# Expert outputs accumulated into the residual in DRAM by scatter-add, with a shorter final norm and a reordered end of routing

A Trainium2 kernel in raw Bass, reviewed for correctness before it was run.

## The reference

~~~python
import jax, jax.numpy as jnp
from jax import lax
import numpy as np
D_MODEL = 1024
BATCH = 1
SEQ = 1024
DEPTH = 1
D_MIX = D_MODEL
SB_HEADS = 8
SB_HEAD_DIM = 64
SB_WIDTH = SB_HEADS * SB_HEAD_DIM
GLA_HEADS = 4
GLA_DK = 64
GLA_DV = 128
GLA_KW = GLA_HEADS * GLA_DK
GLA_VW = GLA_HEADS * GLA_DV
GLA_GATE_RANK = 16
GLA_GATE_TAU = 16.0
GLA_CHUNK = 64
Q_BLOCK = 128
D_IN = 3 * SB_WIDTH + 2 * GLA_KW + 2 * GLA_VW + GLA_GATE_RANK
N_GROUPS = 4
EXPERTS_PER_GROUP = 8
N_EXPERTS = N_GROUPS * EXPERTS_PER_GROUP
TOP_K = 2
D_FF_EXPERT = 512
MOE_BLOCK = 128
RMS_EPS = 1e-6
kernel_name = "hymba_stickbreak_gla_hiermoe"
def rmsnorm(x, g):
    xf = x.astype(jnp.float32)
    inv = lax.rsqrt(jnp.mean(xf * xf, axis=-1, keepdims=True) + RMS_EPS)
    return (xf * inv).astype(x.dtype) * g
def stick_breaking_attention(q, k, v):
    B, H, S, Dh = q.shape
    nb = S // Q_BLOCK
    scale = Dh ** -0.5
    key_pos = jnp.arange(S)
    qb = q.reshape(B, H, nb, Q_BLOCK, Dh).transpose(2, 0, 1, 3, 4)
    def block(args):
        i, q_i = args
        q_pos = i * Q_BLOCK + jnp.arange(Q_BLOCK)
        z = jnp.einsum('bhqd,bhkd->bhqk', q_i, k).astype(jnp.float32) * scale
        mask = key_pos[None, :] < q_pos[:, None]
        log_beta = jax.nn.log_sigmoid(z)
        log_one_minus = jnp.where(mask, jax.nn.log_sigmoid(-z), 0.0)
        later = lax.cumsum(log_one_minus, axis=3, reverse=True) - log_one_minus
        weights = jnp.where(mask, jnp.exp(log_beta + later), 0.0)
        return jnp.einsum('bhqk,bhkd->bhqd', weights.astype(v.dtype), v)
    out = lax.map(block, (jnp.arange(nb), qb))
    return out.transpose(1, 2, 0, 3, 4).reshape(B, H, S, Dh)
def gla_chunked(q, k, v, log_a):
    B, H, S, Dk = q.shape
    Dv = v.shape[-1]
    nc = S // GLA_CHUNK
    def to_chunks(t):
        return t.astype(jnp.float32).reshape(B, H, nc, GLA_CHUNK, t.shape[-1]).transpose(2, 0, 1, 3, 4)
    causal = jnp.tril(jnp.ones((GLA_CHUNK, GLA_CHUNK), dtype=bool))
    def step(state, inp):
        q_c, k_c, v_c, g_c = inp
        b = jnp.cumsum(g_c, axis=2)
        o_inter = jnp.einsum('bhtk,bhkv->bhtv', q_c * jnp.exp(b), state)
        diff = b[:, :, :, None, :] - b[:, :, None, :, :]
        decay = jnp.where(causal[:, :, None], jnp.exp(jnp.minimum(diff, 0.0)), 0.0)
        scores = jnp.einsum('bhtk,bhsk,bhtsk->bhts', q_c, k_c, decay)
        o_intra = jnp.einsum('bhts,bhsv->bhtv', scores, v_c)
        b_last = b[:, :, -1:, :]
        k_dec = k_c * jnp.exp(b_last - b)
        state = jnp.exp(b_last)[:, :, 0, :, None] * state + jnp.einsum('bhsk,bhsv->bhkv', k_dec, v_c)
        return state, o_inter + o_intra
    state0 = jnp.zeros((B, H, Dk, Dv), jnp.float32)
    _, out = lax.scan(step, state0, (to_chunks(q), to_chunks(k), to_chunks(v), to_chunks(log_a)))
    return out.transpose(1, 2, 0, 3, 4).reshape(B, H, S, Dv).astype(v.dtype)
def hybrid_mixer(h, w_in, gla_gate_w2, gla_gate_b, gla_norm_g, w_out):
    B, S, _ = h.shape
    proj = h @ w_in
    sizes = (SB_WIDTH, SB_WIDTH, SB_WIDTH, GLA_KW, GLA_KW, GLA_VW, GLA_VW, GLA_GATE_RANK)
    points = [int(p) for p in np.cumsum(sizes)[:-1]]
    sb_q, sb_k, sb_v, g_q, g_k, g_v, g_r, g_lr = jnp.split(proj, points, axis=-1)
    def heads(t, n):
        return t.reshape(B, S, n, -1).transpose(0, 2, 1, 3)
    o_sb = stick_breaking_attention(heads(sb_q, SB_HEADS), heads(sb_k, SB_HEADS), heads(sb_v, SB_HEADS))
    o_sb = o_sb.transpose(0, 2, 1, 3).reshape(B, S, SB_WIDTH)
    log_a = jax.nn.log_sigmoid((g_lr @ gla_gate_w2 + gla_gate_b).astype(jnp.float32)) / GLA_GATE_TAU
    o_gla = gla_chunked(heads(g_q * (GLA_DK ** -0.5), GLA_HEADS), heads(g_k, GLA_HEADS),
                        heads(g_v, GLA_HEADS), heads(log_a, GLA_HEADS))
    o_gla = rmsnorm(o_gla.transpose(0, 2, 1, 3), gla_norm_g.reshape(GLA_HEADS, GLA_DV))
    o_gla = o_gla.reshape(B, S, GLA_VW) * jax.nn.silu(g_r)
    return jnp.concatenate([o_sb, o_gla], axis=-1) @ w_out
def hierarchical_moe(h, w_group, b_group, w_expert, b_expert, exp_w_gate, exp_w_up, exp_w_down):
    B, S, D = h.shape
    T = B * S
    xt = h.reshape(T, D)
    tok = jnp.arange(T)
    group_logits = (xt @ w_group).astype(jnp.float32) + b_group
    group_prob = jax.nn.softmax(group_logits, axis=-1)
    g_idx = jnp.argmax(group_logits, axis=-1)
    g_p = group_prob[tok, g_idx][:, None]
    exp_logits = ((xt @ w_expert).astype(jnp.float32) + b_expert).reshape(T, N_GROUPS, EXPERTS_PER_GROUP)
    sel = exp_logits[tok, g_idx]
    top_w, top_i = lax.top_k(jax.nn.softmax(sel, axis=-1), TOP_K)
    top_w = top_w / jnp.sum(top_w, axis=-1, keepdims=True)
    gate = g_p * top_w
    expert_id = g_idx[:, None] * EXPERTS_PER_GROUP + top_i
    N = T * TOP_K
    e_flat = expert_id.reshape(N)
    tok_flat = jnp.repeat(jnp.arange(T, dtype=jnp.int32), TOP_K)
    gate_flat = gate.reshape(N)
    order = jnp.argsort(e_flat)
    e_sorted = e_flat[order]
    counts = jnp.bincount(e_flat, length=N_EXPERTS)
    starts = jnp.cumsum(counts) - counts
    padded = (counts + MOE_BLOCK - 1) // MOE_BLOCK * MOE_BLOCK
    padded_ends = jnp.cumsum(padded)
    padded_starts = padded_ends - padded
    dest = padded_starts[e_sorted] + (jnp.arange(N) - starts[e_sorted])
    n_slots = N + N_EXPERTS * MOE_BLOCK
    n_blocks = n_slots // MOE_BLOCK
    slot_tok = jnp.full((n_slots,), T, jnp.int32).at[dest].set(tok_flat[order])
    slot_gate = jnp.zeros((n_slots,), jnp.float32).at[dest].set(gate_flat[order])
    block_start = jnp.arange(n_blocks) * MOE_BLOCK
    block_expert = jnp.minimum(jnp.searchsorted(padded_ends, block_start, side='right'), N_EXPERTS - 1)
    x_pad = jnp.concatenate([xt, jnp.zeros((1, D), xt.dtype)], axis=0)
    xb = x_pad[slot_tok].reshape(n_blocks, MOE_BLOCK, D)
    def expert_block(args):
        e, x_blk = args
        hidden = jax.nn.silu(x_blk @ exp_w_gate[e]) * (x_blk @ exp_w_up[e])
        return hidden @ exp_w_down[e]
    yb = lax.map(expert_block, (block_expert, xb))
    y = yb.reshape(n_slots, D) * slot_gate[:, None].astype(yb.dtype)
    out = jnp.zeros((T + 1, D), y.dtype).at[slot_tok].add(y)[:T]
    return out.reshape(B, S, D)
def setup_inputs(seed: int = 0) -> dict:
    key = jax.random.key(seed)
    ks = jax.random.split(key, 16)
    f32 = jnp.float32
    nrm = lambda k, shape, s: jax.random.normal(k, shape, f32) * s
    return {
        "x": nrm(ks[0], (BATCH, SEQ, D_MODEL), 1.0),
        "ln1_g": 1.0 + nrm(ks[1], (DEPTH, D_MODEL), 0.02),
        "w_in": nrm(ks[2], (DEPTH, D_MODEL, D_IN), D_MODEL ** -0.5),
        "gla_gate_w2": nrm(ks[3], (DEPTH, GLA_GATE_RANK, GLA_KW), GLA_GATE_RANK ** -0.5),
        "gla_gate_b": nrm(ks[4], (DEPTH, GLA_KW), 0.1),
        "gla_norm_g": 1.0 + nrm(ks[5], (DEPTH, GLA_VW), 0.02),
        "w_out": nrm(ks[6], (DEPTH, D_MIX, D_MODEL), D_MIX ** -0.5),
        "ln2_g": 1.0 + nrm(ks[7], (DEPTH, D_MODEL), 0.02),
        "w_group": nrm(ks[8], (DEPTH, D_MODEL, N_GROUPS), D_MODEL ** -0.5),
        "b_group": nrm(ks[9], (DEPTH, N_GROUPS), 0.01),
        "w_expert": nrm(ks[10], (DEPTH, D_MODEL, N_EXPERTS), D_MODEL ** -0.5),
        "b_expert": nrm(ks[11], (DEPTH, N_EXPERTS), 0.01),
        "exp_w_gate": nrm(ks[12], (DEPTH, N_EXPERTS, D_MODEL, D_FF_EXPERT), D_MODEL ** -0.5),
        "exp_w_up": nrm(ks[13], (DEPTH, N_EXPERTS, D_MODEL, D_FF_EXPERT), D_MODEL ** -0.5),
        "exp_w_down": nrm(ks[14], (DEPTH, N_EXPERTS, D_FF_EXPERT, D_MODEL), D_FF_EXPERT ** -0.5),
        "ln_f_g": 1.0 + nrm(ks[15], (D_MODEL,), 0.02),
    }
def reference(x, ln1_g, w_in, gla_gate_w2, gla_gate_b, gla_norm_g, w_out, ln2_g,
              w_group, b_group, w_expert, b_expert, exp_w_gate, exp_w_up, exp_w_down, ln_f_g):
    for l in range(DEPTH):
        h = rmsnorm(x, ln1_g[l])
        x = x + hybrid_mixer(h, w_in[l], gla_gate_w2[l], gla_gate_b[l], gla_norm_g[l], w_out[l])
        h = rmsnorm(x, ln2_g[l])
        x = x + hierarchical_moe(h, w_group[l], b_group[l], w_expert[l], b_expert[l],
                                 exp_w_gate[l], exp_w_up[l], exp_w_down[l])
    return rmsnorm(x, ln_f_g)
_drawn_inputs = setup_inputs
def setup_inputs(seed=0):
    import zlib
    import numpy as np
    out = dict(_drawn_inputs(seed))
    spreads = {}
    factors = {'gla_norm_g': 3.27, 'b_group': 17.548, 'b_expert': 11.849, 'ln_f_g': 8.171, 'ln2_g': 3.125}
    for name, (base, spread) in spreads.items():
        noise = np.random.default_rng([zlib.crc32(name.encode()), seed]).standard_normal(out[name].shape)
        drawn = base * np.exp(spread * noise) if base else spread * noise
        out[name] = __import__('jax').numpy.asarray(drawn.astype(out[name].dtype))
    for name, factor in factors.items():
        out[name] = (out[name] * factor).astype(out[name].dtype)
    return out
~~~

## The kernel before

This version passed the check below.

Parts that the change does not touch are left out, as marked.

~~~python
from contextlib import ExitStack
import numpy as np
import concourse.bass as bass
from concourse import mybir
F32 = mybir.dt.float32
F32R = mybir.dt.float32r
I32 = mybir.dt.int32
U32 = mybir.dt.uint32
ALU = mybir.AluOpType
ACT = mybir.ActivationFunctionType
X = mybir.AxisListType.X
P = 128
T = 1024
D = 1024
NT = T // P
KD = D // P
HALF = 512
NH = T // HALF
SB_HEADS, SB_DIM = 8, 64
SB_PAIRS = SB_HEADS // 2
SB_W = SB_HEADS * SB_DIM
GLA_HEADS, DK, DV = 4, 64, 128
GLA_PAIRS = GLA_HEADS // 2
KW, VW = GLA_HEADS * DK, GLA_HEADS * DV
RANK = 16
TAU = 16.0
D_IN = 3 * SB_W + 2 * KW + 2 * VW + RANK
COL_SB_Q, COL_SB_K, COL_SB_V = 0, SB_W, 2 * SB_W
COL_G_Q = 3 * SB_W
COL_G_K = COL_G_Q + KW
COL_G_V = COL_G_K + KW
COL_G_R = COL_G_V + VW
COL_LR = D_IN - P
TILE_COLS = [x * P + col for x in range(SB_PAIRS) for col in (COL_SB_Q, COL_SB_K, COL_SB_V)]
TILE_COLS += [COL_G_Q, COL_G_K, COL_LR, COL_G_V, COL_G_V + P, COL_G_R, COL_G_R + P]
TILE_COLS += [COL_G_Q + P, COL_G_K + P, COL_G_V + 2 * P, COL_G_V + 3 * P, COL_G_R + 2 * P, COL_G_R + 3 * P]
GLA_FIRST = 3 * SB_PAIRS + 3
LEVELS = 7
GROUPS, PER_GROUP = 4, 8
EXPERTS = GROUPS * PER_GROUP
LOGITS = GROUPS + EXPERTS
FF = 512
KF = FF // P
CAP = 96
MAX_BLOCKS = EXPERTS + 2 * T // (CAP + 1)
MAX_HALVES = (MAX_BLOCKS + 1) // 2
EPS = 1e-6
SCALE = SB_DIM ** -0.5
INVALID = 4096
STRIDE = CAP * -(-T // CAP)
SLOT_ROWS = EXPERTS * (STRIDE + CAP)
LISTS = EXPERTS + 2 * MAX_HALVES + 2
class Chain:
    def __init__(self, eng, sem):
        self.eng, self.sem, self.at, self.n = eng, sem, 0, 0
    def mark(self, ins):
        ins.then_inc(self.sem, 1)
        self.n += 1
    def join(self):
        self.eng.wait_ge(self.sem, self.at + self.n)
    def step(self, ins):
        self.mark(ins)
        self.join()
    def enter(self, i, per):
        base = self.at + self.n
        self.at, self.n = base + i * per, 0
        return base
    def leave(self, base, per, times):
        assert self.n == per, (self.n, per)
        self.at, self.n = base + per * times, 0
# ... lines 71 to 73 left out
def _build(nc, ctx, a):
    def sb(name, shape, dt=F32, c=ctx):
        return c.enter_context(nc.sbuf_tensor(name, shape, dt))
    front_sems, passing = [], [True]
    def sem(name, c=None):
        handle = nc.alloc_semaphore(name=name)
        if passing[0]:
            front_sems.append(handle)
        return handle
    def retire():
        nc.clear_and_free_semaphores(front_sems)
    def dram(name, shape):
        return nc.dram_tensor(name, shape, F32)
    ps = ctx.enter_context(nc.psum_tensor("ps", [P, 8, HALF], F32))
    h2_dram = dram("h2_dram", [T, D])
    y2_dram = dram("y2_dram", [2 * T, D])
    x1_dram = dram("x1_dram", [T, D])
    slots = nc.dram_tensor("slots", [SLOT_ROWS, 4], F32)
    ident = sb("ident", [P, P])
    ones = sb("ones", [P, P])
    eps_t = sb("eps_t", [P, 1])
    chain_v = sem("chain_v")
    chain_g = sem("chain_g")
    chain_a = sem("chain_a")
    made = sem("made")
    front_sems.clear()
    V = Chain(nc.vector, chain_v)
    G = Chain(nc.gpsimd, chain_g)
    A = Chain(nc.scalar, chain_a)
    k = dict(nc=nc, sb=sb, sem=sem, ps=ps, a=a, ident=ident, ones=ones, eps_t=eps_t, V=V, G=G, A=A,
             h2_dram=h2_dram, y2_dram=y2_dram, x1_dram=x1_dram, slots=slots)
    with nc.Block() as block:
        @block.gpsimd
        def _(pool):
            G.step(pool.memset(ident[:], 0.0))
            pool.affine_select(out=ident[:], in_=ident[:], compare_op=ALU.not_equal, fill=1.0, base=0,
                               pattern=[[-1, P]], channel_multiplier=1).then_inc(made, 1)
            pool.memset(ones[:], 1.0).then_inc(made, 1)
            pool.memset(eps_t[:], EPS).then_inc(made, 1)
            pool.wait_ge(made, 3)
    with ExitStack() as c0:
# ... lines 115 to 117 left out
        wo_in = [nc.alloc_semaphore(name=f"wo_in{n}") for n in range(KD)]
        wohi, wolo = (nc.alloc_semaphore(name=n) for n in ("o_wohi", "o_wolo"))
# ... lines 120 to 125 left out
        with ExitStack() as front:
# ... lines 127 to 138 left out
            router = (sb("wr", [P, KD, LOGITS], F32, c0), sb("rb", [P, LOGITS], F32, c0), sb("g2c", [P, KD], F32, c0),
                      nc.alloc_semaphore(name="router_in"))
# ... lines 141 to 149 left out
        with ExitStack() as c:
            combine(k, c, cat, pieces, x1_in, gf, gf_in)
def bank(k, i, n=HALF, p=P):
    return k["ps"][0:p, i, 0:n]
def norm_and_turn(k, c, h_hi, h_lo, xn, w):
# ... lines 155 to 169 left out
    BANK_Q = 6
    with nc.Block() as block:
        @block.sync
        def _(sp):
            for t in range(NT):
                sp.dma_start(xt[:, t, :], a["x"][0, t * P:(t + 1) * P, :]).then_inc(x_in[t], 16)
            with nc.allow_non_contiguous_dma(reason="a thousand gains, features to partitions"):
                sp.dma_start(g1[:], a["ln1_g"][0].rearrange("(k p) -> p k", p=P)).then_inc(g_in, 16)
        @block.gpsimd
        def _(pool):
            for j, col in enumerate((COL_SB_Q, COL_SB_K, COL_SB_V)):
                for t in range(2 if j == 0 else NT):
                    pool.wait_ge(x_in[t], 16)
                pool.dma_start(w_raw[:, j], a["w_in"][0, :, col:col + P].rearrange("(k p) c -> p k c", p=P))\
                    .then_inc(w_first[j], 16)
        @block.scalar
        def _(act):
            A.step(act.activation(spare[:], ones[:, 0:1], ACT.Sqrt))
            for t in range(NT):
                act.wait_ge(x_in[t], 16)
                A.step(act.activation(squares[:], xt[:, t, :], ACT.Square, accum_out=ss[:, t:t + 1]))
                if t % per == per - 1:
                    part = slice(t + 1 - per, t + 1)
                    act.activation(rms[:, part], ss[:, part], ACT.Sqrt, bias=k["eps_t"][:], scale=1.0 / D).then_inc(rms_done, 1)
                if t == per - 1:
                    act.wait_ge(w_first[0], 16)
# ... lines 196 to 202 left out
        def _(dve):
            def normalize(hf):
                part = slice(hf * per, (hf + 1) * per)
                dve.wait_ge(rms_done, hf + 1)
                V.step(dve.reciprocal(inv[:, part], rms[:, part]))
                for t in range(hf * per, (hf + 1) * per):
                    dve.tensor_scalar(xn[:, t, :], xt[:, t, :], inv[:, t:t + 1], None, ALU.mult).then_inc(xn_done, 1)
            def take_lo(n):
                hf, kd = groups[n]
                cols = slice(hf * HALF, (hf + 1) * HALF)
                dve.wait_ge(hi_done, n + 1)
                dve.scalar_tensor_tensor(h_lo[:, kd, cols], bank(k, n % 4), g1[:, kd:kd + 1],
                                         h_hi[:, kd, cols].bitcast(F32), ALU.mult,
                                         ALU.subtract).then_inc(lo_done, 1)
            normalize(0)
            dve.wait_ge(whi_done, 1)
            dve.tensor_tensor(w_lo[:, 0], w_raw[:, 0], w_hi[:, 0].bitcast(F32), ALU.subtract).then_inc(wlo_done, 1)
            dve.wait_ge(g_in, 16)
            for n in range(KD):
# ... lines 222 to 261 left out
def stick_breaking(k, c, h_hi, h_lo, cat, w):
# ... lines 263 to 276 left out
    BANK_TURN, BANK_O, BANK_P = 4, 6, 7
    order = (*range(1, NT, 2), *range(NT - 2, -1, -2))
    STEPS = SB_PAIRS * NT
    TILES = GLA_FIRST + 2
# ... lines 281 to 567 left out
def linear_attention(k, c, h_hi, h_lo, cat, w, wo, router):
# ... lines 569 to 591 left out
    STEPS = GLA_PAIRS * LEVELS
    first = GLA_FIRST
    V0, R0, Q1, K1, V1, R1 = first, first + 2, first + 4, first + 5, first + 6, first + 8
    LAST = first + 10
# ... lines 596 to 610 left out
    with nc.Block() as block:
# ... lines 612 to 1024 left out
        def _(pe):
# ... lines 1026 to 1118 left out
            def outputs(p):
# ... lines 1120 to 1134 left out
                mm.then_inc(o_ready, 1)
            def sums(p, h):
                pe.wait_ge(gated, 2 * p + 2)
                pe.wait_ge(sq_done, 2 * p + h + 1)
                src = e[:, h] if p else norm_place(0, h)
                for hf in range(2):
                    mm = pe.matmul(sum_banks(p, h)[:, hf, :], ones[:], src[:, hf * HALF:(hf + 1) * HALF], start=True, stop=True)
                mm.then_inc(summed, 1)
            def mix_first_half(t, at):
                pe.wait_ge(catlo, t + 1)
# ... lines 1145 to 1151 left out
            for n in range(4):
                pr, hf = divmod(n, 2)
                pe.matmul(bank(k, n), w2[:, pr * P:(pr + 1) * P], low[:, hf * HALF:(hf + 1) * HALF],
                          start=True, stop=True).then_inc(u_done, 1)
            for n in range(5):
                project(n)
# ... lines 1158 to 1196 left out
            mix_first_half(1, 2)
def expert_tiles(k, c, cat, raw, high, lower):
    sb, sem, a = k["sb"], k["sem"], k["a"]
    w, parts = {}, {}
# ... lines 1201 to 1215 left out
def gather_rows(pool, k, x_g, who, gathered, j):
    pool.indirect_dma_start(x_g[0:CAP, j, :], None, k["h2_dram"][:, :],
                            bass.IndirectOffsetOnAxis(ap=who[j][0:CAP, 0:1], axis=0),
                            bounds_check=T - 1, oob_is_err=False).then_inc(gathered[j], 16)
def mix_and_route(k, c, out_c, cat, cat_parts, tiles, wo, router, retire):
    nc, sb, sem, ps, a, ident, ones, V, G = (k[n] for n in ("nc", "sb", "sem", "ps", "a", "ident", "ones", "V", "G"))
    MB = LISTS
# ... lines 1223 to 1237 left out
    JX = -(-T // CAP) - 1
    batches = ((0, 6), (6, 8))
    NB = max(t1 - t0 for t0, t1 in batches)
# ... lines 1241 to 1274 left out
    MADE = 9
    def over(ap, shape):
        return ap.unsqueeze(len(ap.shape)).to_broadcast(shape)
    def mix_bank(t, hf):
        return hf + (2 * (t % 2) if t else 4)
    def x1(t):
        return cat[:, :, t * P:(t + 1) * P]
    def pieces(ap):
        return ap.rearrange("p (a n) -> p a n", n=P)
    with nc.Block(no_gpsimd_drain=True) as block:
        @block.sync
        def _(sp):
            for t in range(2):
                sp.dma_start(x[:, t], a["x"][0, t * P:(t + 1) * P, :]).then_inc(x_in[t], 16)
            sp.dma_start(g2[:], a["ln2_g"][0:1].partition_broadcast(P).rearrange("p o n -> p (o n)")).then_inc(small, 16)
            sp.wait_ge(blank_made, 1)
            sp.dma_start(k["slots"].rearrange("(p r) n -> p (r n)", p=P), blank).then_inc(blanked, 16)
            for n, (tile, dram_, landed) in enumerate((weights["g"], weights["u"])):
                sp.wait_ge(wolo, 4 * n + 4)
# ... lines 1294 to 1296 left out
            for t in range(NT):
                sp.wait_ge(x1_done, t + 1)
                if t + 2 < NT:
                    sp.dma_start(x[:, t % 2], a["x"][0, (t + 2) * P:(t + 3) * P, :]).then_inc(x_in[t % 2], 16)
                sp.dma_start(pieces(k["x1_dram"][t * P:(t + 1) * P, :]), x1(t)).then_inc(x1_out, 16)
                sp.wait_ge(h2_done, t + 1)
                sp.dma_start(k["h2_dram"][t * P:(t + 1) * P, :], h2[:, t % 2]).then_inc(h2_out[t % 2], 16)
            sp.wait_ge(x1_out, 16 * NT)
            sp.wait_ge(turned, 2 * NT)
# ... lines 1306 to 1315 left out
        def _(pool):
            iota = dict(allow_small_or_imprecise_dtypes=True)
            pool.memset(blank, INVALID).then_inc(blank_made, 1)
            pool.iota(iota4[:], [[-1, GROUPS]], base=GROUPS, channel_multiplier=0, **iota).then_inc(made, 1)
            pool.iota(iota8[:], [[-1, PER_GROUP]], base=PER_GROUP, channel_multiplier=0, **iota).then_inc(made, 1)
            pool.iota(iota_e[:], [[1, EXPERTS]], base=0, channel_multiplier=0, **iota).then_inc(made, 1)
            pool.iota(iota_n[:], [[CAP, JX]], base=CAP, channel_multiplier=0, **iota).then_inc(made, 1)
            pool.iota(part0[:], [[0, 1]], base=0, channel_multiplier=1, **iota).then_inc(made, 1)
            pool.iota(part1[:], [[0, 1]], base=1, channel_multiplier=1, **iota).then_inc(made, 1)
            pool.iota(odd[:], [[2, MAX_HALVES - EXPERTS // 2]], base=1, channel_multiplier=0, **iota).then_inc(made, 1)
            pool.affine_select(out=before[:], in_=ones[:], compare_op=ALU.is_gt, fill=0.0, base=0,
                               pattern=[[1, P]], channel_multiplier=-1).then_inc(made, 1)
            G.step(pool.memset(rows[:], 0.0))
            for c_ in range(2):
                for n in range(2):
                    ins = pool.iota(rows[:, :, c_, n], [[P, NT]], base=T * c_ * n, channel_multiplier=1, **iota)
            ins.then_inc(made, 1)
            pool.wait_ge(made, MADE)
            pool.wait_ge(blanked, 16)
            for j in range(2):
                for landed in (scattered[j], more_in[j]):
                    pool.dma_start(nothing[:], k["slots"][SLOT_ROWS - 1:SLOT_ROWS, :]).then_inc(landed, 16)
                    pool.wait_ge(landed, 16)
            for n, (t0, t1) in enumerate(batches):
                pool.wait_ge(slot_done, n + 1)
                for t in range(t0, t1):
                    for c_ in range(2):
                        pool.indirect_dma_start(k["slots"][:, :],
                                                bass.IndirectOffsetOnAxis(ap=slot[:, c_, t:t + 1], axis=0),
                                                rows[:, t, c_, :], None, bounds_check=SLOT_ROWS - 1,
                                                oob_is_err=False).then_inc(listed, 16)
            pool.wait_ge(x1_done, NT)
            for j in range(2):
# ... lines 1349 to 1356 left out
        def _(act):
# ... lines 1358 to 1369 left out
            for t in range(-1, NT):
                if t + 1 < NT:
                    if t >= 1:
                        act.wait_ge(mm_done, t)
                    part = slice(SB_PAIRS if t < 1 else 0, KD)
                    act.activation(cat_hi[:, (t + 1) % 2, part], cat[:, part, (t + 1) * P:(t + 2) * P], ACT.Copy).then_inc(cathi, 1)
                if t >= 0:
                    j = t % 2
                    act.wait_ge(x1_done, t + 1)
                    if t >= 1:
                        act.wait_ge(ss_done, t)
                    act.activation(pieces(sq[:]), x1(t), ACT.Square, accum_out=ss[:, j:j + 1]).then_inc(ss_done, 1)
                    act.wait_ge(ss_done, t + 1)
                    if t >= 2:
# ... lines 1384 to 1396 left out
        def _(dve):
            tt, ts, red = dve.tensor_tensor, dve.tensor_scalar, dve.tensor_reduce
            def choose(n):
# ... lines 1400 to 1414 left out
                V.step(red(gmax_, gl, X, ALU.max))
                tt(t4_, gl, over(gmax_, S4), ALU.subtract).then_inc(need_exp, 1)
                first_of(og_, gl, gmax_, iota4[:], S4, t4b_)
                V.step(tt(t32_, el, og_.unsqueeze(2).to_broadcast([P, m, PER_GROUP, GROUPS]), ALU.mult))
# ... lines 1419 to 1422 left out
                V.step(red(smax2_, sel2_, X, ALU.max))
                tt(less_, smax2_, smax_, ALU.subtract).then_inc(need_exp, 1)
                first_of(o2_, sel2_, smax2_, iota8[:], S8, t8_)
                for c_ in range(2):
# ... lines 1427 to 1456 left out
            def invert(t):
                dve.wait_ge(rms_done, t + 1)
                if t >= 2:
                    dve.wait_ge(h2_done, t - 1)
                    dve.wait_ge(logit_done, t - 1)
                dve.reciprocal(inv[:, t % 2:t % 2 + 1], rms[:, t % 2:t % 2 + 1]).then_inc(inv_done, 1)
                dve.wait_ge(inv_done, t + 1)
            def score(t):
                dve.wait_ge(lg, t + 1)
                dve.scalar_tensor_tensor(logits[:, t, :], bank(k, 6, LOGITS), inv[:, t % 2:t % 2 + 1], rb[:], ALU.mult,
                                         ALU.add).then_inc(logit_done, 1)
            def normalize(t):
                j = t % 2
                if t == 0:
# ... lines 1471 to 1479 left out
            for t in range(-1, NT):
                j = t % 2
                if t + 1 < NT:
                    dve.wait_ge(cathi, t + 2)
                    part = slice(SB_PAIRS if t < 1 else 0, KD)
                    dve.tensor_tensor(cat_lo[:, 1 - j, part], cat[:, part, (t + 1) * P:(t + 2) * P],
                                      cat_hi[:, 1 - j, part].bitcast(F32), ALU.subtract).then_inc(catlo, 1)
                if t >= 1:
                    take_turned(t - 1)
                if t >= 0:
                    dve.wait_ge(x_in[j], 16 * (t // 2) + 16)
                    dve.wait_ge(mm_done, t + 1)
                    dve.tensor_tensor(x1(t), ps[:, mix_bank(t, 0):mix_bank(t, 0) + 2, :].rearrange("p b (a n) -> p (b a) n", n=P),
                                      pieces(x[:, j]), ALU.add).then_inc(x1_done, 1)
                if t >= 1:
                    score(t - 1)
# ... lines 1496 to 1498 left out
                if 0 <= t < NT - 1:
                    invert(t)
                    normalize(t)
                if t == batches[0][1]:
                    dve.wait_ge(made, MADE)
                    dve.wait_ge(logit_done, t)
                    choose(0)
            take_turned(NT - 1)
            invert(NT - 1)
            score(NT - 1)
            dve.wait_ge(logit_done, NT)
            choose(1)
            normalize(NT - 1)
            for m in range(2):
                dve.wait_ge(ghi, m + 1)
                part = slice(4 * m, 4 * m + 4)
                dve.tensor_tensor(g_lo[:, part], w_g[:, part], g_hi[:, part].bitcast(F32), ALU.subtract).then_inc(glo, 1)
            dve.wait_ge(total_done, 1)
            total = ps[:, 6, 0:EXPERTS]
            EJ = [P, EXPERTS, JX]
            V.step(tt(over_cap, over(total, EJ), iota_n[:].unsqueeze(1).to_broadcast(EJ), ALU.is_gt))
            V.step(red(extra[:], over_cap, X, ALU.add))
            V.step(dve.tensor_tensor_scan(upto[:], extra[:], extra[:], 0.0, ALU.add, ALU.bypass))
            count = upto[:, EXPERTS - 1:EXPERTS]
            V.mark(ts(odd[:], odd[:], count, None, ALU.is_le))
            V.mark(ts(le[:], upto[:], part0[:, 0:1], None, ALU.is_le))
# ... lines 1525 to 1538 left out
            V.mark(ts(diag[:, 1, :], ident[:], ejv[:, 1:2], None, ALU.mult))
            V.join()
            dve.sem_inc(ext, 1)
            V.mark(dve.tensor_copy(block_e[:, 0:EXPERTS], iota_e[:]))
            V.mark(dve.memset(block_row[:, 0:EXPERTS], 0))
            dve.wait_ge(ext_mm, 1)
            V.mark(dve.tensor_copy(block_e[:, EXPERTS:MB], ps[:, 5, 0:MB - EXPERTS]))
            V.mark(ts(block_row[:, EXPERTS:MB], ps[:, 5, P:P + MB - EXPERTS], float(STRIDE), None, ALU.add))
            V.join()
        @block.tensor
        def _(pe):
            def place(n):
                t0, t1 = batches[n]
                pe.wait_ge(am_done, n + 1)
                out = ps[:, 7, t0 * EXPERTS:t1 * EXPERTS]
                pe.matmul(out, before[:], am[:, 0:t1 - t0, :].rearrange("p t e -> p (t e)"), start=True, stop=False)
                mm = pe.matmul(out, ones[:], run[:, t0:t1, :].rearrange("p t e -> p (t e)"), start=False, stop=True)
                mm.then_inc(pos_done, 1)
            def turn(t):
# ... lines 1558 to 1599 left out
            pe.wait_ge(logit_done, NT)
            pe.matmul(ps[:, 6, 0:EXPERTS], ones[:], run[:, NT, :], start=True, stop=True).then_inc(total_done, 1)
            pe.wait_ge(ext, 1)
            pe.matmul(ps[:, 5, 0:2 * P], ones[:], diag.rearrange("p a n -> p (a n)"), start=True, stop=True).then_inc(ext_mm, 1)
    return block_e, block_row, halves
def experts(k, c, tables, tiles, cat, x_parts, gf, gf_in):
# ... lines 1606 to 1610 left out
    HF = KF // 2
    d_hi, d_lo = (sb(n, [P, KF, D], F32R, c) for n in ("d_hi", "d_lo"))
    hT_hi, hT_lo = (sb(n, [P, KF, CAP], F32R, c) for n in ("hT_hi", "hT_lo"))
    (g_hi, g_lo, ghi, glo), (u_hi, u_lo, uhi, ulo) = parts["g"], parts["u"]
    where = [sb(f"where{j}", [P, 1], U32, c) for j in range(2)]
    weight = [sb(f"weight{j}", [P, 1], F32, c) for j in range(2)]
    x_hi, x_lo = ([part[:, j, :, 0:CAP] for j in range(2)] for part in x_parts)
    hid = sb("hid", [P, FF], F32, c)
    y = [sb(f"y{j}", [P, D], F32, c) for j in range(2)]
    x1_in = [sem(f"c_x1_in{j}") for j in range(2)]
    where_made = sem("e_where")
    names = "e_turn e_xhi e_xlo e_g e_u e_sig e_gated e_hid e_hturn e_hT e_d e_y e_passed e_dhi e_dlo e_hTlo".split()
    (turned, xhi_done, xlo_done, g_used, u_used, sig_done, gated, hid_done, hturned, hidT_done, d_used, y_done,
     passed, dhi, dlo, hTlo_done) = (sem(n) for n in names)
    def turned_x():
        return ps[:, 4:6, 0:4 * CAP].rearrange("p a (k n) -> p a k n", n=CAP)
    def columns(ap):
        return ap.rearrange("p (a k) n -> p a k n", a=2)
    def turned_h():
# ... lines 1630 to 1634 left out
    with nc.Block(no_gpsimd_drain=True) as block:
        @block.sync
        def _(sp):
# ... lines 1638 to 1643 left out
            for m in range(2):
                sp.wait_ge(glo, m + 1)
                load(sp, w_g, wg, 1, g_in, m)
            for m in range(2):
# ... lines 1648 to 1652 left out
            with sp.Fori(0, n_less) as i:
                for j in range(2):
                    b = 2 * i + j
                    e2 = sp.value_load(block_e[0:1, bass.ds(b + 2, 1)], min_val=0, max_val=EXPERTS - 1)
                    for m in range(2):
                        sp.wait_ge(glo, 2 * b + m + 3)
                        load(sp, w_g, wg, e2, g_in, m)
                    for m in range(2):
                        sp.wait_ge(dlo, 2 * b + m + 1)
                        down(j, e2, m)
                    for m in range(2):
                        sp.wait_ge(ulo, 2 * b + m + 3)
                        load(sp, w_u, wu, e2, u_in, m)
            for j in range(2):
                sp.wait_ge(dlo, 4 * n_less + 2 * j + 2)
                sp.dma_start(cat[:, KF * j:KF * (j + 1), :],
                             k["x1_dram"][j * T // 2:(j + 1) * T // 2, :].rearrange("(t p) n -> p t n", p=P))\
                  .then_inc(x1_in[j], 16)
            sp.dma_start(gf[:], k["a"]["ln_f_g"].rearrange("(o n) -> o n", o=1).partition_broadcast(P)
                         .rearrange("p o n -> p (o n)")).then_inc(gf_in, 16)
        @block.gpsimd
        def _(pool):
            def gather(j):
                gather_rows(pool, k, x_g, who, gathered, j)
            def scatter(j):
                pool.indirect_dma_start(k["y2_dram"][:, :], bass.IndirectOffsetOnAxis(ap=where[j][0:CAP, 0:1], axis=0),
                                        y[j][0:CAP, :], None, bounds_check=2 * T - 1,
                                        oob_is_err=False).then_inc(scattered[j], 16)
            def name_places(j, b):
                at = lists[0:CAP, bass.ds(b, 1), :]
                pool.tensor_copy(where[j][0:CAP, :], at[:, 0, 1:2]).then_inc(where_made, 1)
                pool.tensor_copy(weight[j][0:CAP, :], at[:, 0, 2:3]).then_inc(where_made, 1)
            pool.wait_ge(gathered[0], 16)
            name_rows(pool, lists, who, who_made, 0, slice(2, 3))
            pool.wait_ge(who_made, 3)
            pool.wait_ge(turned, 1)
            gather(0)
            n_less = pool.value_load(halves[0:1, 1:2], min_val=EXPERTS // 2 - 1, max_val=MAX_HALVES - 1)
            with pool.Fori(0, n_less) as i:
                for j in range(2):
# ... lines 1693 to 1698 left out
                    pool.wait_ge(turned, b + 2)
                    pool.sem_inc(passed, 1)
                    gather(1 - j)
                    pool.wait_ge(scattered[j], 16 * i + 16)
                    pool.sem_inc(passed, 1)
                    name_places(j, b)
                    pool.wait_ge(where_made, 2 * b + 2)
                    pool.wait_ge(y_done, b + 3)
                    pool.sem_inc(passed, 1)
                    scatter(j)
                    at = pool.value_load(block_row[0:1, bass.ds(b + EXPERTS, 1)], min_val=0, max_val=STRIDE)
                    e = pool.value_load(block_e[0:1, bass.ds(b + EXPERTS, 1)], min_val=0, max_val=EXPERTS - 1)
                    pool.dma_start(lists[0:CAP, bass.ds(b + EXPERTS, 1), :],
                                   by_position(k)[bass.ds(at, CAP), bass.ds(e, 1), :]).then_inc(more_in[j], 16)
            b = 2 * n_less
            for j in range(2):
                pool.wait_ge(scattered[j], 16 * n_less + 16)
                pool.sem_inc(passed, 1)
                name_places(j, b + j)
            for j in range(2):
                pool.wait_ge(where_made, 2 * b + 4)
                pool.wait_ge(y_done, b + j + 3)
                pool.sem_inc(passed, 1)
                scatter(j)
            for j in range(2):
                pool.wait_ge(scattered[j], 16 * n_less + 32)
                pool.wait_ge(gathered[j], 16 * n_less + 32 - 16 * j)
                pool.wait_ge(more_in[j], 16 * n_less + 16)
        @block.scalar
        def _(act):
            def g_split(b, m, first=False):
                act.wait_ge(g_in[m], 16 * b + 16)
                if not first:
                    act.wait_ge(g_used, 2 * b + m - 1)
                act.activation(g_hi[:, 4 * m:4 * m + 4], w_g[:, 4 * m:4 * m + 4], ACT.Copy).then_inc(ghi, 1)
            def u_split(b, m, first=False):
                act.wait_ge(u_in[m], 16 * b + 16)
                if not first:
# ... lines 1737 to 1741 left out
            def hid_copy(b):
                act.wait_ge(hturned, b + 1)
                act.activation(hT_hi[:], turned_h(), ACT.Copy).then_inc(hidT_done, 1)
            def d_split(b, j, loaded, m, first=False):
                act.wait_ge(d_in[j][m], loaded)
                if not first:
# ... lines 1748 to 1753 left out
            def evict(b, j, i):
                act.wait_ge(d_used, 2 * b + 2)
                act.wait_ge(where_made, 2 * b + 2)
                act.wait_ge(scattered[j], 16 * i + 16)
                act.activation(y[j][0:CAP, :], ps[0:CAP, 2:4, :].rearrange("p b n -> p (b n)"), ACT.Copy,
                               scale=weight[j][0:CAP, 0:1]).then_inc(y_done, 1)
# ... lines 1760 to 1791 left out
        def _(dve):
            def g_split(b, m):
                dve.wait_ge(ghi, 2 * b + m + 1)
                part = slice(4 * m, 4 * m + 4)
                dve.tensor_tensor(g_lo[:, part], w_g[:, part], g_hi[:, part].bitcast(F32), ALU.subtract).then_inc(glo, 1)
            def u_split(b, m):
                dve.wait_ge(uhi, 2 * b + m + 1)
                part = slice(4 * m, 4 * m + 4)
                dve.tensor_tensor(u_lo[:, part], w_u[:, part], u_hi[:, part].bitcast(F32), ALU.subtract).then_inc(ulo, 1)
            def x_split(b, j):
                dve.wait_ge(xhi_done, b + 1)
                dve.tensor_tensor(columns(x_lo[j]), turned_x(), columns(x_hi[j]).bitcast(F32),
                                  ALU.subtract).then_inc(xlo_done, 1)
            def gate_mul(b):
                dve.wait_ge(sig_done, b + 1)
# ... lines 1807 to 1811 left out
            def h_split(b):
                dve.wait_ge(hidT_done, b + 1)
                dve.tensor_tensor(hT_lo[:], turned_h(), hT_hi[:].bitcast(F32), ALU.subtract).then_inc(hTlo_done, 1)
            def d_split(b, j, m):
                dve.wait_ge(dhi, 2 * b + m + 1)
                part = slice(HF * m, HF * (m + 1))
                dve.tensor_tensor(d_lo[:, part], w_d[j][:, part], d_hi[:, part].bitcast(F32), ALU.subtract).then_inc(dlo, 1)
            u_split(0, 0)
            x_split(0, 0)
# ... lines 1821 to 1852 left out
        def _(pe):
# ... lines 1854 to 1860 left out
            def turn_h(b):
# ... lines 1862 to 1865 left out
                mm.then_inc(hturned, 1)
            def rows(out, xs, ws, first, last, used):
                for n in range(first, last):
                    x_, w_ = ((xs[0], ws[0]), (xs[1], ws[0]), (xs[0], ws[1]))[n % 3]
# ... lines 1870 to 1872 left out
            def gate_rows(b, j, first, last):
                if first == 0:
                    pe.wait_ge(glo, 2 * b + 1)
                if first <= 3 * KD // 2 < last:
                    rows(bank(k, 0, FF, CAP), (x_hi[j], x_lo[j]), (g_hi, g_lo), first, 3 * KD // 2, g_used)
                    first = 3 * KD // 2
                    pe.wait_ge(glo, 2 * b + 2)
                rows(bank(k, 0, FF, CAP), (x_hi[j], x_lo[j]), (g_hi, g_lo), first, last, g_used)
            def up_rows(b, j, m):
                pe.wait_ge(ulo, 2 * b + m + 1)
                rows(bank(k, 1, FF, CAP), (x_hi[j], x_lo[j]), (u_hi, u_lo), 12 * m, 12 * m + 12, u_used)
            def down(b):
# ... lines 1885 to 1887 left out
                for f in range(KF):
                    if f % HF == 0:
                        pe.wait_ge(dlo, 2 * b + f // HF + 1)
                    for n, (x_, w_) in enumerate(((hT_hi, d_hi), (hT_hi, d_lo), (hT_lo, d_hi))):
                        for m in range(D // HALF):
# ... lines 1893 to 1919 left out
            gate_rows(b + 1, 1, 0, 15)
            turn_h(b)
            gate_rows(b + 1, 1, 15, 24)
            down(b)
            up_rows(b + 1, 1, 0)
            up_rows(b + 1, 1, 1)
            turn_h(b + 1)
            down(b + 1)
    return x1_in
def combine(k, c, cat, ya, x1_in, gf, gf_in):
    nc, sb, sem, ps, a, ident = (k[n] for n in ("nc", "sb", "sem", "ps", "a", "ident"))
    yb = sb("c_yb", [P, NT, D], F32, c)
    x1 = cat
    sq = sb("c_sq", [P, D], F32, c)
    ss, rms, inv = (sb(n, [P, NT], F32, c) for n in ("c_ss", "c_rms", "c_inv"))
    loads = [sem(f"c_loads{t}") for t in range(NT)]
    sum1, added, summed, ssd, rmsd, invd, od, stored = (
        sem(f"c_{n}") for n in ("sum1", "added", "summed", "ss", "rms", "inv", "out", "stored"))
    def on_pe(t):
        return t % 2 == 1
    def total(t):
        return ps[:, t - 1:t + 1, :].rearrange("p b n -> p (b n)") if on_pe(t) else x1[:, t]
    def wait_total(eng, t):
        if on_pe(t):
            eng.wait_ge(summed, t // 2 + 1)
        else:
            eng.wait_ge(added, t // 2 + 1)
    def store(eng, t):
        eng.wait_ge(od, t + 1)
        eng.dma_start(a["out"][0, t * P:(t + 1) * P, :], ya[:, t]).then_inc(stored, 16)
    with nc.Block(no_gpsimd_drain=True) as block:
        @block.sync
        def _(sp):
            for t in range(NT):
                rows = slice(t * P, (t + 1) * P)
                sp.dma_start(ya[:, t], k["y2_dram"][rows, :]).then_inc(loads[t], 16)
                sp.dma_start(yb[:, t], k["y2_dram"][T + t * P:T + (t + 1) * P, :]).then_inc(loads[t], 16)
            sp.wait_ge(stored, 16 * NT)
        @block.tensor
        def _(pe):
            for t in range(1, NT, 2):
                pe.wait_ge(x1_in[t // 4], 16)
                for h in range(2):
                    pe.matmul(ps[:, t - 1 + h, :], ident[:], x1[:, t, h * HALF:(h + 1) * HALF], start=True, stop=False)
            for t in range(1, NT, 2):
                pe.wait_ge(loads[t], 32)
                for h in range(2):
                    cols = slice(h * HALF, (h + 1) * HALF)
                    pe.matmul(ps[:, t - 1 + h, :], ident[:], ya[:, t, cols], start=False, stop=False)
                    mm = pe.matmul(ps[:, t - 1 + h, :], ident[:], yb[:, t, cols], start=False, stop=True)
                mm.then_inc(summed, 1)
        @block.vector
        def _(dve):
            def sums(t):
                dve.wait_ge(loads[t], 32)
                dve.tensor_tensor(ya[:, t], ya[:, t], yb[:, t], ALU.add).then_inc(sum1, 1)
                dve.wait_ge(sum1, t // 2 + 1)
                dve.wait_ge(x1_in[t // 4], 16)
                dve.tensor_tensor(x1[:, t], x1[:, t], ya[:, t], ALU.add).then_inc(added, 1)
            def final(t):
                dve.wait_ge(rmsd, t + 1)
                dve.reciprocal(inv[:, t:t + 1], rms[:, t:t + 1]).then_inc(invd, 1)
                dve.wait_ge(invd, t + 1)
                wait_total(dve, t)
                dve.scalar_tensor_tensor(ya[:, t], total(t), inv[:, t:t + 1], gf[:], ALU.mult, ALU.mult).then_inc(od, 1)
            dve.wait_ge(gf_in, 16)
            sums(0)
            final(0)
            for t in range(2, NT, 2):
                sums(t)
                final(t - 1)
                final(t)
            final(NT - 1)
        @block.scalar
        def _(act):
            for t in range(NT):
                wait_total(act, t)
                if t >= 1:
                    act.wait_ge(ssd, t)
                act.activation(sq[:], total(t), ACT.Square, accum_out=ss[:, t:t + 1]).then_inc(ssd, 1)
                act.wait_ge(ssd, t + 1)
                act.activation(rms[:, t:t + 1], ss[:, t:t + 1], ACT.Sqrt, bias=k["eps_t"][:], scale=1.0 / D).then_inc(rmsd, 1)
                if t >= 2:
                    store(act, t - 2)
            for t in range(NT - 2, NT):
                store(act, t)
def kernel(**inputs):
    import concourse.bacc as bacc
    from concourse.bass_utils import run_bass_kernel_spmd
    nc = bacc.Bacc("TRN2", target_bir_lowering=False, num_devices=1)
    arrays, args = {}, {}
    for name, value in inputs.items():
        arr = np.ascontiguousarray(value)
        arrays[name] = arr
        args[name] = nc.dram_tensor(name, arr.shape, mybir.dt.from_np(arr.dtype), kind="ExternalInput").ap()
    args["out"] = nc.dram_tensor("out", (1, T, D), F32, kind="ExternalOutput").ap()
# ... lines 2016 to 2019 left out
~~~

## The change

The mixture-of-experts output no longer goes through a separate array with one row per token and choice. Each expert block's weighted rows are added straight onto the residual rows of `x1_dram` by an accumulating indirect DMA, one scatter at a time. The last stage then loads the finished residual, normalizes it and stores it, with no sums on PE or DVE. At the end of routing, the last `normalize` moves forward and the split of the first gate weights moves back, so that the routing tables are ready sooner.

~~~diff
--- before.py
+++ after.py
@@ -85,9 +85,8 @@
     def dram(name, shape):
         return nc.dram_tensor(name, shape, F32)
     ps = ctx.enter_context(nc.psum_tensor("ps", [P, 8, HALF], F32))
     h2_dram = dram("h2_dram", [T, D])
-    y2_dram = dram("y2_dram", [2 * T, D])
     x1_dram = dram("x1_dram", [T, D])
     slots = nc.dram_tensor("slots", [SLOT_ROWS, 4], F32)
     ident = sb("ident", [P, P])
     ones = sb("ones", [P, P])
@@ -100,9 +99,9 @@
     V = Chain(nc.vector, chain_v)
     G = Chain(nc.gpsimd, chain_g)
     A = Chain(nc.scalar, chain_a)
     k = dict(nc=nc, sb=sb, sem=sem, ps=ps, a=a, ident=ident, ones=ones, eps_t=eps_t, V=V, G=G, A=A,
-             h2_dram=h2_dram, y2_dram=y2_dram, x1_dram=x1_dram, slots=slots)
+             h2_dram=h2_dram, x1_dram=x1_dram, slots=slots)
     with nc.Block() as block:
         @block.gpsimd
         def _(pool):
             G.step(pool.memset(ident[:], 0.0))
@@ -1327,9 +1326,9 @@
                                pattern=[[1, P]], channel_multiplier=-1).then_inc(made, 1)
             G.step(pool.memset(rows[:], 0.0))
             for c_ in range(2):
                 for n in range(2):
-                    ins = pool.iota(rows[:, :, c_, n], [[P, NT]], base=T * c_ * n, channel_multiplier=1, **iota)
+                    ins = pool.iota(rows[:, :, c_, n], [[P, NT]], base=0, channel_multiplier=1, **iota)
             ins.then_inc(made, 1)
             pool.wait_ge(made, MADE)
             pool.wait_ge(blanked, 16)
             for j in range(2):
@@ -1504,16 +1503,12 @@
                     dve.wait_ge(logit_done, t)
                     choose(0)
             take_turned(NT - 1)
             invert(NT - 1)
+            normalize(NT - 1)
             score(NT - 1)
             dve.wait_ge(logit_done, NT)
             choose(1)
-            normalize(NT - 1)
-            for m in range(2):
-                dve.wait_ge(ghi, m + 1)
-                part = slice(4 * m, 4 * m + 4)
-                dve.tensor_tensor(g_lo[:, part], w_g[:, part], g_hi[:, part].bitcast(F32), ALU.subtract).then_inc(glo, 1)
             dve.wait_ge(total_done, 1)
             total = ps[:, 6, 0:EXPERTS]
             EJ = [P, EXPERTS, JX]
             V.step(tt(over_cap, over(total, EJ), iota_n[:].unsqueeze(1).to_broadcast(EJ), ALU.is_gt))
@@ -1544,8 +1539,12 @@
             dve.wait_ge(ext_mm, 1)
             V.mark(dve.tensor_copy(block_e[:, EXPERTS:MB], ps[:, 5, 0:MB - EXPERTS]))
             V.mark(ts(block_row[:, EXPERTS:MB], ps[:, 5, P:P + MB - EXPERTS], float(STRIDE), None, ALU.add))
             V.join()
+            for m in range(2):
+                dve.wait_ge(ghi, m + 1)
+                part = slice(4 * m, 4 * m + 4)
+                dve.tensor_tensor(g_lo[:, part], w_g[:, part], g_hi[:, part].bitcast(F32), ALU.subtract).then_inc(glo, 1)
         @block.tensor
         def _(pe):
             def place(n):
                 t0, t1 = batches[n]
@@ -1616,9 +1615,10 @@
     weight = [sb(f"weight{j}", [P, 1], F32, c) for j in range(2)]
     x_hi, x_lo = ([part[:, j, :, 0:CAP] for j in range(2)] for part in x_parts)
     hid = sb("hid", [P, FF], F32, c)
     y = [sb(f"y{j}", [P, D], F32, c) for j in range(2)]
-    x1_in = [sem(f"c_x1_in{j}") for j in range(2)]
+    x1_in = [sem(f"c_x1_in{t}") for t in range(NT)]
+    sp_passed = sem("e_sp_passed")
     where_made = sem("e_where")
     names = "e_turn e_xhi e_xlo e_g e_u e_sig e_gated e_hid e_hturn e_hT e_d e_y e_passed e_dhi e_dlo e_hTlo".split()
     (turned, xhi_done, xlo_done, g_used, u_used, sig_done, gated, hid_done, hturned, hidT_done, d_used, y_done,
      passed, dhi, dlo, hTlo_done) = (sem(n) for n in names)
@@ -1662,23 +1662,24 @@
                         down(j, e2, m)
                     for m in range(2):
                         sp.wait_ge(ulo, 2 * b + m + 3)
                         load(sp, w_u, wu, e2, u_in, m)
-            for j in range(2):
-                sp.wait_ge(dlo, 4 * n_less + 2 * j + 2)
-                sp.dma_start(cat[:, KF * j:KF * (j + 1), :],
-                             k["x1_dram"][j * T // 2:(j + 1) * T // 2, :].rearrange("(t p) n -> p t n", p=P))\
-                  .then_inc(x1_in[j], 16)
             sp.dma_start(gf[:], k["a"]["ln_f_g"].rearrange("(o n) -> o n", o=1).partition_broadcast(P)
                          .rearrange("p o n -> p (o n)")).then_inc(gf_in, 16)
+            sp.wait_ge(dlo, 4 * n_less + 4)
+            sp.sem_inc(sp_passed, 1)
+            sp.wait_ge(scattered[1], 16 * n_less + 32)
+            sp.sem_inc(sp_passed, 1)
+            for t in range(NT):
+                sp.dma_start(cat[:, t, :], k["x1_dram"][t * P:(t + 1) * P, :]).then_inc(x1_in[t], 16)
         @block.gpsimd
         def _(pool):
             def gather(j):
                 gather_rows(pool, k, x_g, who, gathered, j)
             def scatter(j):
-                pool.indirect_dma_start(k["y2_dram"][:, :], bass.IndirectOffsetOnAxis(ap=where[j][0:CAP, 0:1], axis=0),
-                                        y[j][0:CAP, :], None, bounds_check=2 * T - 1,
-                                        oob_is_err=False).then_inc(scattered[j], 16)
+                pool.indirect_dma_start(k["x1_dram"][:, :], bass.IndirectOffsetOnAxis(ap=where[j][0:CAP, 0:1], axis=0),
+                                        y[j][0:CAP, :], None, bounds_check=T - 1,
+                                        oob_is_err=False, compute_op=ALU.add).then_inc(scattered[j], 16)
             def name_places(j, b):
                 at = lists[0:CAP, bass.ds(b, 1), :]
                 pool.tensor_copy(where[j][0:CAP, :], at[:, 0, 1:2]).then_inc(where_made, 1)
                 pool.tensor_copy(weight[j][0:CAP, :], at[:, 0, 2:3]).then_inc(where_made, 1)
@@ -1704,8 +1705,10 @@
                     name_places(j, b)
                     pool.wait_ge(where_made, 2 * b + 2)
                     pool.wait_ge(y_done, b + 3)
                     pool.sem_inc(passed, 1)
+                    pool.wait_ge(scattered[1 - j], 16 * i + 16 + 16 * j)
+                    pool.sem_inc(passed, 1)
                     scatter(j)
                     at = pool.value_load(block_row[0:1, bass.ds(b + EXPERTS, 1)], min_val=0, max_val=STRIDE)
                     e = pool.value_load(block_e[0:1, bass.ds(b + EXPERTS, 1)], min_val=0, max_val=EXPERTS - 1)
                     pool.dma_start(lists[0:CAP, bass.ds(b + EXPERTS, 1), :],
@@ -1717,8 +1720,10 @@
                 name_places(j, b + j)
             for j in range(2):
                 pool.wait_ge(where_made, 2 * b + 4)
                 pool.wait_ge(y_done, b + j + 3)
+                pool.sem_inc(passed, 1)
+                pool.wait_ge(scattered[1 - j], 16 * n_less + 16 + 16 * j)
                 pool.sem_inc(passed, 1)
                 scatter(j)
             for j in range(2):
                 pool.wait_ge(scattered[j], 16 * n_less + 32)
@@ -1925,85 +1930,38 @@
             up_rows(b + 1, 1, 1)
             turn_h(b + 1)
             down(b + 1)
     return x1_in
-def combine(k, c, cat, ya, x1_in, gf, gf_in):
-    nc, sb, sem, ps, a, ident = (k[n] for n in ("nc", "sb", "sem", "ps", "a", "ident"))
-    yb = sb("c_yb", [P, NT, D], F32, c)
-    x1 = cat
+def combine(k, c, x, out, x_in, gf, gf_in):
+    nc, sb, sem, a = (k[n] for n in ("nc", "sb", "sem", "a"))
     sq = sb("c_sq", [P, D], F32, c)
     ss, rms, inv = (sb(n, [P, NT], F32, c) for n in ("c_ss", "c_rms", "c_inv"))
-    loads = [sem(f"c_loads{t}") for t in range(NT)]
-    sum1, added, summed, ssd, rmsd, invd, od, stored = (
-        sem(f"c_{n}") for n in ("sum1", "added", "summed", "ss", "rms", "inv", "out", "stored"))
-    def on_pe(t):
-        return t % 2 == 1
-    def total(t):
-        return ps[:, t - 1:t + 1, :].rearrange("p b n -> p (b n)") if on_pe(t) else x1[:, t]
-    def wait_total(eng, t):
-        if on_pe(t):
-            eng.wait_ge(summed, t // 2 + 1)
-        else:
-            eng.wait_ge(added, t // 2 + 1)
-    def store(eng, t):
-        eng.wait_ge(od, t + 1)
-        eng.dma_start(a["out"][0, t * P:(t + 1) * P, :], ya[:, t]).then_inc(stored, 16)
+    ssd, rmsd, invd, od, stored = (sem(f"c_{n}") for n in ("ss", "rms", "inv", "out", "stored"))
     with nc.Block(no_gpsimd_drain=True) as block:
         @block.sync
         def _(sp):
             for t in range(NT):
-                rows = slice(t * P, (t + 1) * P)
-                sp.dma_start(ya[:, t], k["y2_dram"][rows, :]).then_inc(loads[t], 16)
-                sp.dma_start(yb[:, t], k["y2_dram"][T + t * P:T + (t + 1) * P, :]).then_inc(loads[t], 16)
+                sp.wait_ge(od, t + 1)
+                sp.dma_start(a["out"][0, t * P:(t + 1) * P, :], out[:, t]).then_inc(stored, 16)
             sp.wait_ge(stored, 16 * NT)
-        @block.tensor
-        def _(pe):
-            for t in range(1, NT, 2):
-                pe.wait_ge(x1_in[t // 4], 16)
-                for h in range(2):
-                    pe.matmul(ps[:, t - 1 + h, :], ident[:], x1[:, t, h * HALF:(h + 1) * HALF], start=True, stop=False)
-            for t in range(1, NT, 2):
-                pe.wait_ge(loads[t], 32)
-                for h in range(2):
-                    cols = slice(h * HALF, (h + 1) * HALF)
-                    pe.matmul(ps[:, t - 1 + h, :], ident[:], ya[:, t, cols], start=False, stop=False)
-                    mm = pe.matmul(ps[:, t - 1 + h, :], ident[:], yb[:, t, cols], start=False, stop=True)
-                mm.then_inc(summed, 1)
         @block.vector
         def _(dve):
-            def sums(t):
-                dve.wait_ge(loads[t], 32)
-                dve.tensor_tensor(ya[:, t], ya[:, t], yb[:, t], ALU.add).then_inc(sum1, 1)
-                dve.wait_ge(sum1, t // 2 + 1)
-                dve.wait_ge(x1_in[t // 4], 16)
-                dve.tensor_tensor(x1[:, t], x1[:, t], ya[:, t], ALU.add).then_inc(added, 1)
-            def final(t):
+            dve.wait_ge(gf_in, 16)
+            for t in range(NT):
                 dve.wait_ge(rmsd, t + 1)
                 dve.reciprocal(inv[:, t:t + 1], rms[:, t:t + 1]).then_inc(invd, 1)
                 dve.wait_ge(invd, t + 1)
-                wait_total(dve, t)
-                dve.scalar_tensor_tensor(ya[:, t], total(t), inv[:, t:t + 1], gf[:], ALU.mult, ALU.mult).then_inc(od, 1)
-            dve.wait_ge(gf_in, 16)
-            sums(0)
-            final(0)
-            for t in range(2, NT, 2):
-                sums(t)
-                final(t - 1)
-                final(t)
-            final(NT - 1)
+                dve.wait_ge(x_in[t], 16)
+                dve.scalar_tensor_tensor(out[:, t], x[:, t], inv[:, t:t + 1], gf[:], ALU.mult, ALU.mult).then_inc(od, 1)
         @block.scalar
         def _(act):
             for t in range(NT):
-                wait_total(act, t)
+                act.wait_ge(x_in[t], 16)
                 if t >= 1:
                     act.wait_ge(ssd, t)
-                act.activation(sq[:], total(t), ACT.Square, accum_out=ss[:, t:t + 1]).then_inc(ssd, 1)
+                act.activation(sq[:], x[:, t], ACT.Square, accum_out=ss[:, t:t + 1]).then_inc(ssd, 1)
                 act.wait_ge(ssd, t + 1)
                 act.activation(rms[:, t:t + 1], ss[:, t:t + 1], ACT.Sqrt, bias=k["eps_t"][:], scale=1.0 / D).then_inc(rmsd, 1)
-                if t >= 2:
-                    store(act, t - 2)
-            for t in range(NT - 2, NT):
-                store(act, t)
 def kernel(**inputs):
     import concourse.bacc as bacc
     from concourse.bass_utils import run_bass_kernel_spmd
     nc = bacc.Bacc("TRN2", target_bir_lowering=False, num_devices=1)
~~~

## The check

The check is the build for the chip, then a run in the instruction-level simulator with its race detector on. The run must end, and the outputs must be finite and agree with the reference within bounds. The ways it can end:

A. it passes
B. a data race: two accesses to the same memory (SBUF, PSUM or DRAM) that nothing orders, a PSUM bank conflict among them
C. a semaphore race: a wait that different increments can meet, or an increment or clear that is not ordered with a wait and can change what the wait sees
D. deadlock or hang: instructions wait on each other for ever, whether the build finds the cycle, the simulator stops, or the run times out
E. NaN or inf turns up in an output or on the way
F. wrong values: finite, but they differ from the reference by more than the check allows
G. a read of memory that was never written or still holds another tile's data, or an access out of bounds
H. the build refuses the kernel: no space, an operand or instruction that the hardware rules do not allow, or a check of the builder such as low-precision accumulation
I. the chip stops the program with an error

## The review, before the run

**Scatter-add into `x1_dram` (most at stake).** An accumulate reads its destination and writes it later, so two scatters must never be in flight on the same rows. The Trainium skill's DMA page says the second must wait for the first one's semaphore.
- `scattered[j]` starts at 16, from the `nothing` loads in the routing block.
- Trip i, j=0 waits `scattered[1]` >= 16i+16, which is every scatter(1) of earlier trips. It then raises `scattered[0]` to 16i+32.
- Trip i, j=1 waits `scattered[0]` >= 16i+32, which is the scatter just issued.
- In the tail, j=0 waits `scattered[1]` >= 16·n_less+16 and j=1 waits `scattered[0]` >= 16·n_less+32.
- All scatters therefore form one chain. Every awaited DMA was issued earlier in Pool's own order, so there is no cycle.

**Against the residual stores.** SP writes `x1_dram` in the routing block and ends with `sp.wait_ge(x1_out, 16 * NT)`. The block boundary then orders Pool after it. The kernel already relies on that boundary for `block_e` and `block_row`.

**Against the reload.** SP waits `scattered[1]` >= 16·n_less+32. The last scatter(1) was issued only after the last scatter(0) had landed, so one wait covers both. `dlo` >= 4·n_less+4 is the full count (two halves, two blocks, n_less+1 pairs). It frees all of `cat` from the down weights; DVE's split follows ACT's `dhi`, so both readers are covered.

**Indices.** With `base=0` both row columns hold the token. `where` takes column 1, so it names rows 0..1023, matching `bounds_check=T - 1`. Empty entries are 4096 and are dropped.

**Duplicates.** A repeated destination inside one DMA would lose an addend. A block belongs to one expert and a token's two choices are different experts, so rows are unique. A block processed twice was harmless under plain writes but would now count twice. The odd padding block is the place to worry. The extra `CAP` rows per expert beyond `STRIDE`, and `max_val=STRIDE` on the row load, point to padding reading blank rows. The defining lines are partly hidden.

**Buffers y and where.** `evict` still waits `scattered[j]` >= 16i+16 before rewriting `y[j]`, and `name_places` runs after the same wait.

**`passed` and `sp_passed`.** These only follow waits, and no visible line waits on either. The extra increments change no visible count.

**`gf` loaded earlier.** It is indexed `gf[:]` like allocated tensors, whereas views such as `over_cap` and `blank` are used bare. It appears to own its space, and its reader waits `gf_in`.

**Routing order.** `normalize(NT-1)` needs `inv` (made by `invert`) and its h2 slot. SP's store of tile 5 does not depend on `score(7)` or `choose(1)`. `score` reads the same `inv` column later, unchanged. The `g_lo` split now comes after `ext_mm`. PE's `total_done` and `ext_mm` depend on `logit_done` and `ext`, not on `glo`. The visible waits on `glo` are in the expert block.

**`combine`.** Each tile has its own `x1_in[t]`, awaited by ACT and DVE. `sq` is guarded by `ssd`, `ss` by `ssd` t+1, `rms` by `rmsd`, `inv` by `invd`, and the store by `od`; SP waits `stored` 128. `c_sq` may now sit where `c_yb` did, over expert buffers. Pool has awaited all scatters, gathers and list loads, and the block boundary covers the engines.

**Build.** fp32 accumulate is issued from Pool, the only path allowed to accumulate. Semaphores fall by four overall (seven added, eleven removed), and SBUF use falls by `c_yb`.

**Numerics.** x1 + y_a + y_b is summed in fp32, in a different order only.

**Least trust:** the accumulating indirect DMA itself, meaning its ordering with the residual stores and its empty padding blocks.

A 85%, B 5%, C 2%, D 1%, E 0.5%, F 3%, G 1%, H 2%, I 0.5%

Forecast: A

## The result

The version passed the check. It also gave the right result on a Trainium2 chip.

## Why

The check passed and the chip result was right, so what follows explains why. No run with a line removed is shown; each "would have" below is not run.

**One accumulate in flight at a time.** An accumulating DMA reads its destination and writes it later, and the Trainium skill's DMA page says another write landing in between is lost. The new wait is `pool.wait_ge(scattered[1 - j], 16 * i + 16 + 16 * j)`.
- Each `scattered[j]` enters the expert block at 16, from the `nothing` loads.
- In trip 0, j=0 needs `scattered[1]` at 16, which it has. Then scatter(0) takes `scattered[0]` to 32.
- In trip 0, j=1 needs `scattered[0]` at 32, the scatter just issued. In trip 1, j=0 needs `scattered[1]` at 32, the scatter issued in trip 0.
- The tail repeats this with `n_less` for `i`.

Every awaited scatter is issued before its wait in Pool's own order, so these waits add no cycle. Without the `+ 16 * j` term, the j=1 wait would already be met, because `scattered[0]` had reached 16·i+16 before scatter(0) was issued. Blocks of two experts that share a token could then have overlapped on its row.

**Residual stored before it is added to.** SP's routing block contains `sp.wait_ge(x1_out, 16 * NT)`, and x1 is stored with eight increments of 16 on that semaphore. The scatters belong to the following block.

**Residual read after the last add.** SP waits `scattered[1]` at 16·n_less+32 before the eight loads. The last scatter(1) was issued only after the last scatter(0) had landed, so this one count covers all. A wait on `scattered[0]` alone could have left the last scatter(1) in flight. The count `dlo` >= 4·n_less+4 frees `cat`: two halves for each of 2·n_less+2 blocks.

**Indices and bound move together.** `base=0` puts the token in both columns, and the bound became `T - 1`. With the old base, the second choice of token t would have named row 1024+t. That is out of bounds and silently dropped, so the values would have been wrong.

**Each real row counted once.** Plain writes forgave a block that ran twice; adds do not. Blank entries hold 4096 and are dropped. The extra block starts are made with `float(STRIDE), None, ALU.add`. STRIDE is 96·11 = 1056, and an expert can fill at most 1024 rows. An entry that gets nothing from PE would therefore start at row 1056, inside the blank rows. The lines that fill `diag` are partly left out, so this is a reading of the visible lines that fits the pass.

**Routing order.** The `g_lo` split now stands after `ext_mm` on DVE. The PE lines shown for `total_done` and `ext_mm` wait on `logit_done` and `ext`, not on `glo`. The run ended, so the left-out lines hold no cycle with it.

**Not settled:** what `passed` and `sp_passed` serve, since no printed line waits on them, and behaviour under routings other than the ones run.

## On a chip

A simulator pass leaves open how a real accumulating DMA behaves when another write reaches the same bytes, and the skill's DMA page says a write that lands between the accumulate's read and its write is lost on trn2. Here the version also gave the right result on a Trainium2 chip, which agrees with the `scattered` chain closing that gap; no run with other routings or timings is shown.

## The review in hindsight

The forecast was right. The step that decided it was counting `scattered` through trip i and the tail: "All scatters therefore form one chain. Every awaited DMA was issued earlier in Pool's own order, so there is no cycle." That answered both the race and the deadlock, and it also justified SP's single wait on `scattered[1]`.

One detail is loose. The review says SP "ends with `sp.wait_ge(x1_out, 16 * NT)`"; a `turned` wait and left-out lines follow it. The ordering conclusion is unaffected.

On the padding block, the review stopped at the extra `CAP` rows and `max_val=STRIDE`. The visible `float(STRIDE), None, ALU.add` on `block_row` was stronger support: an entry that receives zero from PE starts at STRIDE.

## What to carry to other kernels

When plain scattered writes become accumulating ones, check three things: that no accumulate is in flight together with another accumulate, a plain write or a read of the same rows, that live (in-bounds) indices within one DMA are unique, and that no block with live indices runs twice. Count the completion semaphores from their starting values through the first trip, a general trip and the tail. When the destination array changes, check the index base and the bounds check as a pair, since dropped rows raise no error where `oob_is_err=False`.
